# A change to a kernel

A Trainium2 kernel in raw Bass. Each change is traced through the code before it is run; then its result is given, and at the end why.

## The inputs

From the reference program:

~~~python
D_MODEL = 1024
BATCH = 1
SEQ = 256
DEPTH = 2
POOL_WINDOWS = (2, 4, 8, 16)
N_POOL_GROUPS = 4
POOL_GROUP_DIM = 64
POOL_WIDTH = N_POOL_GROUPS * POOL_GROUP_DIM
DIFF_HEADS = 6
DIFF_HEAD_DIM = 64
DIFF_V_DIM = 2 * DIFF_HEAD_DIM
DIFF_QK = 2 * DIFF_HEADS * DIFF_HEAD_DIM
DIFF_WIDTH = DIFF_HEADS * DIFF_V_DIM
DIFF_QBLOCK = 128
CONV_CH = 256
CONV_WIDTH = 31
MOBA_HEADS = 6
MOBA_HEAD_DIM = 128
MOBA_WIDTH = MOBA_HEADS * MOBA_HEAD_DIM
MOBA_BLOCK = 256
MOBA_TOPK = 3
MOBA_QCHUNK = 16
MIX_WIDTH = POOL_WIDTH + DIFF_WIDTH
AB_IN = POOL_WIDTH + 2 * DIFF_QK + DIFF_WIDTH
CD_IN = 2 * CONV_CH + 3 * MOBA_WIDTH
D_FF = -(-8 * D_MODEL // (3 * 256)) * 256
N_AB = (DEPTH + 1) // 2
N_CD = DEPTH // 2
EPS = 1e-6
NEG = -1e30
kernel_name = "hybrid_pool_diffattn_conformer_moba_trunk"
_drawn_inputs = setup_inputs
def setup_inputs(seed: int = 0) -> dict:
    key = jax.random.key(seed)
    ks = jax.random.split(key, 20)
    f32 = jnp.float32
    def nrm(k, shape, s):
        return jax.random.normal(k, shape, f32) * s
    return {
        "x": nrm(ks[0], (BATCH, SEQ, D_MODEL), 1.0),
        "norm_mix_g": 1.0 + nrm(ks[1], (DEPTH, D_MODEL), 0.02),
        "norm_ffn_g": 1.0 + nrm(ks[2], (DEPTH, D_MODEL), 0.02),
        "norm_final_g": 1.0 + nrm(ks[3], (D_MODEL,), 0.02),
        "ab_w_in": nrm(ks[4], (N_AB, D_MODEL, AB_IN), D_MODEL ** -0.5),
        "ab_w_out": nrm(ks[5], (N_AB, MIX_WIDTH, D_MODEL), MIX_WIDTH ** -0.5),
        "pool_w": nrm(ks[6], (N_AB, N_POOL_GROUPS, POOL_GROUP_DIM, POOL_GROUP_DIM), POOL_GROUP_DIM ** -0.5),
        "pool_scale": 1.0 + nrm(ks[7], (N_AB, POOL_WIDTH), 0.02),
        "diff_lambda": nrm(ks[8], (N_AB, 4, DIFF_HEAD_DIM), 0.1),
        "diff_subln_g": 1.0 + nrm(ks[9], (N_AB, DIFF_V_DIM), 0.02),
        "cd_w_in": nrm(ks[10], (N_CD, D_MODEL, CD_IN), D_MODEL ** -0.5),
        "cd_w_out": nrm(ks[11], (N_CD, MIX_WIDTH, D_MODEL), MIX_WIDTH ** -0.5),
        "conv_w": nrm(ks[12], (N_CD, CONV_WIDTH, CONV_CH), CONV_WIDTH ** -0.5),
        "conv_b": nrm(ks[13], (N_CD, CONV_CH), 0.02),
        "conv_ln_g": 1.0 + nrm(ks[14], (N_CD, CONV_CH), 0.02),
        "conv_ln_b": nrm(ks[15], (N_CD, CONV_CH), 0.02),
        "ffn_w_gate": nrm(ks[16], (DEPTH, D_MODEL, D_FF), D_MODEL ** -0.5),
        "ffn_w_up": nrm(ks[17], (DEPTH, D_MODEL, D_FF), D_MODEL ** -0.5),
        "ffn_w_down": nrm(ks[18], (DEPTH, D_FF, D_MODEL), D_FF ** -0.5),
    }
def setup_inputs(seed=0):
    import zlib
    import numpy as np
    out = dict(_drawn_inputs(seed))
    spreads = {}
    factors = {'norm_ffn_g': 3.253,
     'norm_final_g': 3.013,
     'pool_scale': 7.182,
     'diff_subln_g': 3.933,
     'conv_b': 5.781,
     'conv_ln_g': 8.0,
     'conv_ln_b': 8.0}
    for name, (base, spread) in spreads.items():
        noise = np.random.default_rng([zlib.crc32(name.encode()), seed]).standard_normal(out[name].shape)
        drawn = base * np.exp(spread * noise) if base else spread * noise
        out[name] = __import__('jax').numpy.asarray(drawn.astype(out[name].dtype))
    for name, factor in factors.items():
        out[name] = (out[name] * factor).astype(out[name].dtype)
    return out
~~~

## The kernel

This version passes the check below. Parts that the changes do not touch are left out, as marked.

~~~python
import math
from contextlib import ExitStack
import concourse.bass as bass
from concourse import mybir
F32 = mybir.dt.float32
F32R = mybir.dt.float32r
BF16 = mybir.dt.bfloat16
ALU = mybir.AluOpType
ACT = mybir.ActivationFunctionType
AX_X = mybir.AxisListType.X
P = 128
HALVES = 2
# ... lines 13 to 21 left out
PROB_T_BANKS = ((6, 7), (6, 3), (7, 4))
OUT_BANK = (3, 7, 5)
Y_BANK = (3, 7, 6)
def trunk(nc, x, norm_mix_g, norm_ffn_g, norm_final_g, ab_w_in, ab_w_out, pool_w, diff_lambda,
          diff_subln_g, cd_w_in, cd_w_out, channel_params, ffn_w_gate, ffn_w_up, ffn_w_down, out):
    SEQ, D = x.shape
    KC = D // P
    POOL = pool_w.shape[1] * pool_w.shape[0]
    DFF = ffn_w_gate.shape[2]
    TAPS = channel_params.shape[1] - 4
# ... lines 32 to 35 left out
    NCH = DFF // 256
    HALFD = D // 2
    assert SEQ == 2 * P and D == 1024 and DFF % 256 == 0 and POOL == 256 and CONV == 256
    NAT = (4, 5)
    mix0 = [0, NAT[0] + 6 + 4 + 3 * NCH]
    out0 = [mix0[l] + NAT[l] + 6 for l in range(2)]
    ffn0 = [out0[l] + 4 for l in range(2)]
    SLABS = ffn0[1] + 3 * NCH
# ... lines 44 to 53 left out
    with ctx:
        def sb(name, shape, dt=F32):
            return ctx.enter_context(nc.sbuf_tensor(name, shape, dt))
        def sem(name):
            return ctx.enter_context(nc.semaphore(name))
# ... lines 59 to 69 left out
        qT = sb("qT", [P, 2, SEQ])
        kT = sb("kT", [P, 2, 2, SEQ])
        work = sb("work", [P, 12, P])
        probT = sb("probT", [P, 2, 3, P])
        o_sb = sb("o_sb", [P, HALVES, 2, P])
# ... lines 75 to 90 left out
        sums = sb("sums", [P, 8])
        coef = sb("coef", [P, 8])
        rsum = sb("rsum", [P, 8])
# ... lines 94 to 97 left out
        bank = ctx.enter_context(nc.psum_tensor("bank", [P, 8, 512], F32))
# ... lines 99 to 108 left out
        x_loaded = [sem(f"x_loaded{i}") for i in range(HALVES)]
# ... lines 110 to 115 left out
        slab_used = sem("slab_used")
# ... lines 117 to 123 left out
        normed_t = sem("normed_t")
        xt_hi = sem("xt_hi")
        xt_lo = sem("xt_lo")
        nat_done = sem("nat_done")
        nat_copied = sem("nat_copied")
        q_done = sem("q_done")
        q_copied = sem("q_copied")
        k_copied = sem("k_copied")
# ... lines 132 to 135 left out
        prob_t = sem("prob_t")
        probT_a = sem("probT_a")
        probT_b = sem("probT_b")
# ... lines 139 to 144 stand in the diff
        branch_t = sem("branch_t")
        branch_act = sem("branch_act")
        branch_dve = sem("branch_dve")
        branch_lo = sem("branch_lo")
        conv_step = sem("conv_step")
        lam_exp = sem("lam_exp")
        up_done = sem("up_done")
# ... lines 152 to 154 left out
        act_t = sem("act_t")
        at_hi = sem("at_hi")
        at_lo = sem("at_lo")
        acc_done = sem("acc_done")
# ... lines 159 to 168 left out
        def _(sp):
# ... lines 170 to 172 left out
            def load_columns(s, parts, k0, nk, static_slot):
                into_slot(s)
                width = sum(w for _, _, w in parts)
# ... lines 176 to 188 left out
            def load_gain(st):
                g = [norm_mix_g[0:1, :], norm_ffn_g[0:1, :], norm_mix_g[1:2, :], norm_ffn_g[1:2, :],
                     norm_final_g][st]
                if st:
                    sp.wait_ge(normed, 4 * st)
                sp.dma_start(gain[:, :], g.broadcast_to([P, D]))\
                  .then_inc(gain_loaded, 16)
            def load_mix_in(l):
                w = (ab_w_in, cd_w_in)[l]
                s = mix0[l]
# ... lines 199 to 202 left out
                    units = [[(w, 0, POOL), (w, c_v, 256)], two(w, c_v + 256, 512)]
                else:
# ... lines 205 to 210 stand in the diff
                        s += 1
                if l == 1:
# ... lines 213 to 226 left out
            def load_ffn(l):
                def up(i, par):
                    s = up_slab(l, i)
                    for a in range(2):
                        load_columns(s + a, [(ffn_w_gate[l], i * 256, 256), (ffn_w_up[l], i * 256, 256)],
                                     4 * a, 4, par + a)
                def down(i, par):
                    load_rows(down_slab(l, i), ffn_w_down[l], i * 256, par)
                for i in range(2):
                    up(i, up_slab(l, i))
                down(0, down_slab(l, 0))
                with sp.Fori(2, NCH) as i:
# ... lines 239 to 246 stand in the diff
                load_gain(2 * l + 1)
                for o in range(4):
# ... lines 249 to 251 left out
            for half in range(HALVES):
                sp.wait_ge(normed, 16 + 2 * half + 2)
                sp.dma_start(out[half * P:(half + 1) * P, :], h[:, half, :]).then_inc(out_stored, 16)
            sp.wait_ge(out_stored, 16 * HALVES)
# ... lines 256 to 301 left out
        def _(act):
            A = nc.scalar.activation
            def split_hi(s, static_slot=None, turn=None):
# ... lines 305 to 307 left out
                if static_slot is not None or s >= SLOTS:
                    act.wait_ge(slab_used, s - SLOTS + 1)
                A(w_hi[:, t % SLOTS, :], raw[:, t % RAW_SLOTS, :], ACT.Copy).then_inc(hi_ready, 1)
            def split_his(*slabs):
                for s in slabs:
                    if s < SLABS:
                        split_hi(s)
            def norm_squares(st, half):
                for b in range(2):
                    if st == 0:
                        if b == 0:
                            act.wait_ge(x_loaded[half], 16)
                    else:
                        act.wait_ge(h_added, 4 * (st - 1) + 2 * half + b + 1)
                    if b == 1 or half == 1 or st > 0:
                        act.wait_ge(squared, 4 * st + 2 * half + b)
                    A(xn[:, b * HALFD:(b + 1) * HALFD], h[:, half, b * HALFD:(b + 1) * HALFD], ACT.Square,
                      accum_out=sumsq[:, 2 * half + b:2 * half + b + 1]).then_inc(squared, 1)
            def norm_hi(st, half):
                for b in range(2):
                    act.wait_ge(normed_t, 4 * st + 2 * half + b + 1)
# ... lines 329 to 336 stand in the diff
                b0, *b1 = SCORE_BANKS[j]
                act.wait_ge(nmax_ready, g + 1)
                for m in range(maps):
                    A(p0[:, m, :], bank[:, b0, m * P:(m + 1) * P], ACT.Exp, bias=nmax[:, m:m + 1],
                      scale=scale, accum_out=sums[:, m:m + 1])
                for m in range(maps):
                    c = (m % 2) * 256
                    last = A(p1[:, m, :], bank[:, b1[m // 2], c:c + 256], ACT.Exp,
                             bias=nmax[:, 4 + m:5 + m], scale=scale, accum_out=sums[:, 4 + m:5 + m])
# ... lines 346 to 354 stand in the diff
                    last = A(o_sb[:, i // 2, i % 2, :], bank[:, OUT_BANK[j], i * P:(i + 1) * P], ACT.Square,
                             accum_out=osq[:, i:i + 1])
                last.then_inc(o_squared, 1)
            def y_hi_evac(l, j):
                act.wait_ge(y_t, 3 * l + j + 1)
                A(yT_hi[:, :, 2 + 2 * j:4 + 2 * j, :],
                  bank[:, Y_BANK[j], :].rearrange("p (h k t) -> p h k t", h=2, k=2), ACT.Copy).then_inc(y_hi, 1)
            def mix0_act():
                for half in range(HALVES):
                    act.wait_ge(*((nat_done, 1) if half == 0 else (slab_used, 2)))
                    A(u_sb[:, half, :], bank[:, 4, 0:POOL], ACT.Copy)
                    A(v[:, half, 0:256], bank[:, 4, 256:512], ACT.Copy).then_inc(nat_copied, 1)
                    act.wait_ge(*((nat_done, 2) if half == 0 else (slab_used, 4)))
# ... lines 368 to 376 stand in the diff
                    A(dT[:, 2 * i:2 * i + 2, :].rearrange("p g t -> p (g t)"), bank[0:64, 6 + i, :], ACT.Copy)\
# ... lines 378 to 399 stand in the diff
                o_squares(2)
                y_hi_evac(0, 2)
                split_his(17)
            def mix1_act():
                m = mix0[1]
                o = out0[1]
                for half in range(HALVES):
                    act.wait_ge(*((nat_done, 3) if half == 0 else (slab_used, m + 2)))
                    A(tmp_t[:, half, :], bank[:, 4, 256:512], ACT.Tanh, scale=0.5).then_inc(branch_act, 1)
                    act.wait_ge(*((nat_done, 4) if half == 0 else (slab_used, m + 4)))
                    A(v[:, half, 0:512], bank[:, 5, :], ACT.Copy).then_inc(nat_copied, 1)
                act.wait_ge(branch_t, 4)
                A(conv_in[:, :, PAD:PAD + SEQ], bank[:, 6, :].rearrange("p (c t) -> p c t", c=2), ACT.Copy,
                  scale=0.5).then_inc(branch_act, 1)
                split_his(m + 6)
                for half in range(HALVES):
                    act.wait_ge(*((nat_done, 5) if half == 0 else (slab_used, m + 5)))
# ... lines 417 to 438 stand in the diff
                      bias=chan_half[:, c, 1:2], scale=chan_half[:, c, 0:1]).then_inc(branch_act, 1)
                act.wait_ge(branch_dve, BR_CONV_W)
                A(yT_hi[:, :, 0:2, :].rearrange("p h c t -> p c h t"),
                  conv_acc.rearrange("p c (h t) -> p c h t", h=2), ACT.Copy, scale=0.5).then_inc(branch_act, 1)
                split_his(ffn0[1] + 3)
            def ffn_act(l):
                U = 22 * l
                def tanh(i, half, p):
                    if half == 0:
                        act.wait_ge(up_done, NCH * l + i + 1)
                    else:
                        act.wait_ge(slab_used, up_slab(l, i) + 2)
                    A(tmp_t[:, p, :], bank[:, 4 + p, 0:256], ACT.Tanh, scale=0.5).then_inc(tanh_done, 1)
                def at_hi_evac(n, p, ip, half):
                    act.wait_ge(act_t, U + n + 1)
                    A(actT_hi[:, half, 2 * ip:2 * ip + 2, :].rearrange("p k t -> p (k t)"),
                      bank[:, 6 + p, 0:256], ACT.Copy).then_inc(at_hi, 1)
                f = ffn0[l]
                norm_squares(2 * l + 1, 0)
# ... lines 458 to 466 stand in the diff
                split_his(f + 6, f + 7)
                at_hi_evac(1, 1, 1, 0)
                tanh(1, 1, 1)
                at_hi_evac(2, 0, 0, 1)
                def chunk(i, p):
                    s, static = up_slab(l, i) + 3, up_slab(l, 2 + p) + 3
                    def split(a):
                        first = (static + a) // RAW_SLOTS + 1
                        split_hi(s + a, static + a, 16 * LOADS * (i + (first - 2 - p)))
                    split(0)
                    tanh(i, 0, 0)
# ... lines 478 to 515 left out
        def _(dve):
            V = nc.vector
            chain = [0]
            def link(ins):
                chain[0] += 1
                ins.then_inc(dve_chain, 1)
                dve.wait_ge(dve_chain, chain[0])
            def split_lo(s, static=None):
                t = s if static is None else static
# ... lines 525 to 527 left out
            def split_los(*slabs):
                for s in slabs:
# ... lines 530 to 540 stand in the diff
                n = 4 * st + 2 * half
                dve.wait_ge(squared, n + 1)
                link(V.tensor_scalar(meansq[:, half:half + 1], sumsq[:, 2 * half:2 * half + 1],
                                     D * EPS, None, ALU.add))
                dve.wait_ge(squared, n + 2)
                V.tensor_scalar(meansq[:, half:half + 1], meansq[:, half:half + 1],
                                sumsq[:, 2 * half + 1:2 * half + 2], 1.0 / D, ALU.add, ALU.mult)\
                    .then_inc(pow_asked, 1)
                dve.wait_ge(pow_done, pow_no("norm", st, half))
                dve.wait_ge(gain_loaded, 16 * (st + 1))
                for b in range(2):
                    c = slice(b * HALFD, (b + 1) * HALFD)
                    dst = xn[:, c] if st < 4 else h[:, half, c]
                    V.scalar_tensor_tensor(dst, h[:, half, c], rstd[:, half:half + 1], gain[:, c],
                                           ALU.mult, ALU.mult).then_inc(normed, 1)
            def norm_lo(st, half):
                for b in range(2):
                    dve.wait_ge(xt_hi, 4 * st + 2 * half + b + 1)
                    hi = xT_hi[:, half, 4 * b:4 * b + 4, :].rearrange("p k t -> p (k t)")
# ... lines 560 to 569 stand in the diff
                g, maps = 3 * l + j, 4 if l == 0 else 2
                scale = float(64 if l == 0 else 128) ** -0.5
# ... lines 572 to 574 left out
                if maps == 4:
                    V.reduce_max(rmax[:, 4:6], bank[:, b1[0], :].rearrange("p (m k) -> p m k", m=2), AX_X)
                    link(V.reduce_max(rmax[:, 6:8], bank[:, b1[1], :].rearrange("p (m k) -> p m k", m=2), AX_X))
                    V.tensor_scalar(nmax[:, :], rmax[:, :], -scale, None, ALU.mult).then_inc(nmax_ready, 1)
                else:
                    link(V.reduce_max(rmax[:, 4:6], bank[:, b1[0], :].rearrange("p (m k) -> p m k", m=2), AX_X))
                    both = rmax[:, :].rearrange("p (q m) -> p q m", q=2)[:, :, 0:2]
                    V.tensor_scalar(nmax[:, :].rearrange("p (q m) -> p q m", q=2)[:, :, 0:2], both,
                                    -scale, None, ALU.mult).then_inc(nmax_ready, 1)
            def combine(j):
                dve.wait_ge(exp_done, j + 1)
                link(V.reciprocal(rsum[:, :], sums[:, :]))
                link(V.tensor_tensor(rsum[:, :], rsum[:, :], coef[:, :], ALU.mult))
                for q, pq in ((0, p0), (1, p1)):
                    for hd in range(2):
                        last = V.tensor_scalar(pq[:, 2 * hd, :], pq[:, 2 * hd, :],
                                               rsum[:, 4 * q + 2 * hd:4 * q + 2 * hd + 1], None, ALU.mult)
                link(last)
                for q, pq in ((0, p0), (1, p1)):
                    for hd in range(2):
                        last = V.scalar_tensor_tensor(
                            pq[:, 2 * hd, :], pq[:, 2 * hd + 1, :],
                            rsum[:, 4 * q + 2 * hd + 1:4 * q + 2 * hd + 2], pq[:, 2 * hd, :], ALU.mult, ALU.add)
                last.then_inc(probs_ready, 1)
# ... lines 599 to 608 stand in the diff
                dve.wait_ge(o_squared, j + 1)
                V.tensor_scalar(osq[:, :], osq[:, :], 1.0 / HD, EPS, ALU.mult, ALU.add).then_inc(pow_asked, 1)
                dve.wait_ge(pow_done, pow_no("head", j))
# ... lines 612 to 624 stand in the diff
                V.tensor_tensor(yT_lo[:, :, 2 + 2 * j:4 + 2 * j, :],
                                bank[:, Y_BANK[j], :].rearrange("p (h k t) -> p h k t", h=2, k=2),
                                yT_hi[:, :, 2 + 2 * j:4 + 2 * j, :].bitcast(F32), ALU.subtract).then_inc(y_lo, 1)
            def prepare():
                dve.wait_ge(params_loaded, 64)
                prod = lam_in[:, :, :].rearrange("p (a b) n -> p a b n", b=2)
                link(V.tensor_tensor(prod[:, :, 0, :], prod[:, :, 0, :], prod[:, :, 1, :], ALU.mult))
                V.reduce_sum(lam_t[:, 0:2], prod[:, :, 0, :], AX_X).then_inc(lam_exp, 1)
                link(V.memset(coef[:, :], 1.0))
                V.memset(kT[64:P, 0, :, :], 0.0)
                link(V.memset(kT[0:64, 1, :, :], 0.0))
                link(V.tensor_scalar(subg[:, :], subg[:, :], 1.0 - LAM_INIT, None, ALU.mult))
                link(V.tensor_scalar(chan_half[:, :, :], chan[:, :, TAPS + 1:TAPS + 3], 0.5, None, ALU.mult))
            def lambda_coef():
                dve.wait_ge(lam_exp, 2)
                link(V.tensor_scalar(lam_t[:, 0:1], lam_t[:, 3:4], lam_t[:, 2:3], -LAM_INIT,
                                     ALU.subtract, ALU.add))
                odd = coef[:, :].rearrange("p (a b) -> p a b", b=2)[:, :, 1]
                link(V.tensor_scalar(odd, odd, lam_t[:, 0:1], None, ALU.mult))
            def mix0_dve():
                prepare()
# ... lines 646 to 678 stand in the diff
            conv_n = [0]
            def conv(n):
                for _ in range(n):
                    k = conv_n[0]
                    if k >= 2 * TAPS:
                        return
                    tap, c = divmod(k, 2)
                    src = conv_in[:, c, tap:tap + SEQ]
                    w = chan[:, c, tap:tap + 1]
                    if tap == 0:
                        V.tensor_scalar(conv_acc[:, c, :], src, w, chan[:, c, TAPS:TAPS + 1], ALU.mult, ALU.add)\
                            .then_inc(conv_step, 1)
                    else:
                        dve.wait_ge(conv_step, k - 1)
                        V.scalar_tensor_tensor(conv_acc[:, c, :], src, w, conv_acc[:, c, :],
                                               ALU.mult, ALU.add).then_inc(conv_step, 1)
                    conv_n[0] += 1
            def mix1_dve():
                m, o, f = mix0[1], out0[1], ffn0[1]
                V.memset(conv_in[:, :, 0:PAD], 0.0).then_inc(branch_dve, 1)
                for half in range(HALVES):
                    dve.wait_ge(branch_act, 4 + half + 1)
                    V.scalar_tensor_tensor(tmp_a[:, half, :], tmp_t[:, half, :], 1.0, bank[:, 4, 0:256],
                                           ALU.add, ALU.mult).then_inc(branch_dve, 1)
# ... lines 703 to 741 stand in the diff
                link(last)
                for half in range(HALVES):
                    last = V.bn_aggr(mv[:, half, :], stats[:, half, :])
                link(last)
# ... lines 746 to 748 left out
                for half in range(HALVES):
                    last = V.tensor_scalar(tmp_a[:, half, :], bank[:, 7, half * 256:(half + 1) * 256],
                                           mv[:, half, 0:1], rstd[:, 2 + half:3 + half], ALU.subtract, ALU.mult)
                last.then_inc(branch_dve, 1)
                split_los(f + 2)
# ... lines 754 to 759 left out
                V.scalar_tensor_tensor(conv_acc[:, :, :], conv_in[:, :, 0:SEQ], 1.0, conv_acc[:, :, :],
                                       ALU.add, ALU.mult).then_inc(branch_dve, 1)
# ... lines 762 to 767 left out
                last.then_inc(branch_lo, 1)
                split_los(f + 3)
            def ffn_dve(l):
                U = 22 * l
                def activate(n, p):
                    dve.wait_ge(tanh_done, U + n + 1)
                    V.scalar_tensor_tensor(tmp_a[:, p, :], tmp_t[:, p, :], 1.0, bank[:, 4 + p, 0:256],
                                           ALU.add, ALU.mult).then_inc(gated, 1)
                    dve.wait_ge(gated, U + n + 1)
                    V.scalar_tensor_tensor(tmp_a[:, p, :], tmp_a[:, p, :], 0.5, bank[:, 4 + p, 256:512],
                                           ALU.mult, ALU.mult).then_inc(act_ready, 1)
# ... lines 779 to 783 left out
                f = ffn0[l]
                norm_add(2 * l + 1, 0)
                norm_scale(2 * l + 1, 0)
                norm_lo(2 * l + 1, 0)
# ... lines 788 to 796 stand in the diff
                split_los(f + 6, f + 7)
                at_lo_evac(1, 1, 1, 0)
                activate(3, 1)
                at_lo_evac(2, 0, 0, 1)
                def chunk(i, p):
                    s = up_slab(l, i) + 3
                    static = up_slab(l, 2 + p) + 3
                    split_lo(s, static)
                    activate(2 * i, 0)
                    at_lo_evac(2 * i - 1, 1, 1 - p, 1)
                    split_lo(s + 1, static + 1)
                    activate(2 * i + 1, 1)
# ... lines 809 to 840 left out
            split_los(mix0[1] + 5)
            mix1_dve()
            ffn_dve(1)
            for half in range(HALVES):
# ... lines 845 to 847 left out
        def _(pe):
            T = nc.tensor
            def split_product(o, st_hi, st_lo, mv_hi, mv_lo, first, last):
                T.matmul(o, st_hi, mv_lo, start=first, stop=False)
                T.matmul(o, st_hi, mv_hi, start=False, stop=False)
# ... lines 853 to 861 stand in the diff
                    last = split_product(bank[:, b, 0:width], xT_hi[:, half, k, :], xT_lo[:, half, k, :],
                                         hi, lo, k == 0, k == KC - 1)
                    if release and k % per == per - 1:
                        last.then_inc(slab_used, 1)
                if not release:
                    last.then_inc(done, 1)
            def norm_transposes(st, half):
                for b in range(2):
                    pe.wait_ge(normed, 4 * st + 2 * half + b + 1)
                    if half:
                        pe.wait_ge(xt_lo, 4 * st + b + 1)
                    for k in range(4):
                        last = T.transpose(bank[:, 6 + b, k * P:(k + 1) * P], xn[:, (4 * b + k) * P:(4 * b + k + 1) * P],
                                           ident[:, :])
                    last.then_inc(normed_t, 1)
            def x_ready(st, half):
                pe.wait_ge(xt_lo, 4 * st + 2 * half + 2)
            def qk_chunk(l, j):
                s = mix0[l] + NAT[l] + 2 * j
                pe.wait_ge(lo_ready, s + 2)
                for sub in range(4):
                    for k in range(KC):
                        hi, lo = w_part(s + k // 4, (k % 4) * 512 + sub * P, P)
                        last = split_product(bank[:, 4 + sub // 2, (sub % 2) * 256:(sub % 2) * 256 + 256],
                                             hi, lo, xT_hi[:, :, k, :], xT_lo[:, :, k, :], k == 0, k == KC - 1)
                        if sub == 3 and k % 4 == 3:
                            last.then_inc(slab_used, 1)
                    if sub == 1:
                        last.then_inc(q_done, 1)
            def scores(l, j):
# ... lines 892 to 898 stand in the diff
                    sub, parity = divmod(m, 2) if l == 0 else (m, 0)
                    o = bank[:, b0, m * P:(m + 1) * P]
                    T.matmul(o, qT[:, sub, 0:P], kT[:, parity, sub, 0:P], start=True, stop=False)
                    T.matmul(o, ident_b[:, :], mask_b[:, :], start=False, stop=True)
                for m in range(maps):
                    sub, parity = divmod(m, 2) if l == 0 else (m, 0)
                    c = 256 * (m % 2)
                    T.matmul(bank[:, b1[m // 2], c:c + 256], qT[:, sub, P:2 * P], kT[:, parity, sub, :],
# ... lines 907 to 910 left out
            def attend(l, j):
                g = 3 * l + j
                step = 2 if l == 0 else 1
                if l == 0:
                    pe.wait_ge(probs_ready, j + 1)
                else:
                    pe.wait_ge(exp_done, g + 1)
                if j:
                    pe.wait_ge(y_lo, g)
                for hd in range(2):
                    b = PROB_T_BANKS[j][hd]
                    m = step * hd
# ... lines 923 to 930 stand in the diff
                    o = bank[:, OUT_BANK[j], (2 + hd) * P:(3 + hd) * P]
                    T.matmul(o, probT[:, hd, 1, :], v[:, 0, head], start=True, stop=False)
# ... lines 933 to 953 stand in the diff
                    pe.wait_ge(y_lo, 3 * l + k0 // 2)
                else:
                    pe.wait_ge(branch_lo, l + 1)
                rows_product(out0[l] + o, out0[l] + o, half, yT_hi[:, half, k0:k0 + 2, :],
                                    yT_lo[:, half, k0:k0 + 2, :], o == 0, o == 3, half == 1)
            def pool_differences():
                pe.wait_ge(consts, CONSTS_MADE)
                for g in range(4):
                    b, c = 6 + g // 2, 256 * (g % 2)
                    ch = slice(g * 64, (g + 1) * 64)
# ... lines 964 to 968 left out
            def pool_map():
                pe.wait_ge(branch_act, 2)
                for g in range(4):
                    r = slice(64 * (g % 2), 64 * (g % 2) + 64)
# ... lines 973 to 975 left out
            def mix(l):
                st, m = 2 * l, mix0[l]
# ... lines 978 to 985 stand in the diff
                    pe.wait_ge(nat_copied, 1)
                else:
                    pe.wait_ge(branch_dve, 2)
                unit(m, m, 1, 4, release=True, done=nat_done)
                pe.wait_ge(nat_copied, 2 if l == 0 else 5)
                unit(m + 2, m + 2, 1, 5, release=True, done=nat_done)
                if l == 0:
                    pe.wait_ge(nat_copied, 4)
                else:
                    pe.wait_ge(branch_dve, 3)
                    for c in range(2):
                        for half in range(HALVES):
# ... lines 998 to 1000 left out
                    unit(m + 4, m + 4, 0, 4, 256, 1, done=nat_done)
                    pe.wait_ge(nat_copied, 6)
                    unit(m + 4, m + 4, 1, 5, 256, 1, release=True, done=nat_done)
                    pe.wait_ge(nat_copied, 8)
                g = 3 * l
                qk_chunk(l, 0)
# ... lines 1007 to 1030 stand in the diff
                else:
                    pe.wait_ge(conv_step, 2 * TAPS)
                    for half in range(HALVES):
# ... lines 1034 to 1037 left out
                    out_slab(l, 1, 1)
                    y_transposes(l, 2)
                    pe.wait_ge(branch_dve, 4)
                    for c in range(2):
                        for half in range(HALVES):
                            last = T.transpose(bank[:, 4, c * 256 + half * P:c * 256 + (half + 1) * P],
                                               tmp_a[:, half, c * P:(c + 1) * P], ident[:, :])
                    last.then_inc(branch_t, 1)
                    out_slab(l, 2, 0)
# ... lines 1047 to 1063 stand in the diff
                        pe.wait_ge(at_lo, U + n - 1)
                    for k in range(2):
                        last = T.transpose(bank[:, 6 + p, k * P:(k + 1) * P], tmp_a[:, p, k * P:(k + 1) * P],
                                           ident[:, :])
                    last.then_inc(act_t, 1)
                def down(i, n, static, half, ip, first=False, final=False):
                    pe.wait_ge(at_lo, U + n + 1)
                    rows_product(down_slab(l, i), static, half, actT_hi[:, half, 2 * ip:2 * ip + 2, :],
                                        actT_lo[:, half, 2 * ip:2 * ip + 2, :], first, final, half == 1)
                st = 2 * l + 1
# ... lines 1074 to 1083 stand in the diff
                transposes(2, 0)
                down(0, 0, f + 4, 0, 0, first=True)
                down(0, 2, f + 4, 1, 0, first=True)
                def chunk(i, p):
                    su, sd = up_slab(l, 2 + p), down_slab(l, 1 + p)
                    up(i, 0, 2 * i, su)
                    transposes(2 * i - 1, 1)
                    down(i - 1, 2 * i - 2 if in_register(i) else unit_no(i - 1, 0), sd, 0, 1 - p)
                    up(i, 1, 2 * i + 1, su)
# ... lines 1093 to 1098 left out
                up(e, 0, 2 * e, up_slab(l, e))
                transposes(2 * e - 1, 1)
                up(e, 1, 2 * e + 1, up_slab(l, e))
                transposes(2 * e, 0)
                down(e - 1, 2 * e - 2, down_slab(l, e - 1), 0, (e - 1) % 2)
                transposes(2 * e + 1, 1)
# ... lines 1105 to 1112 stand in the diff
                ffn(l)
CONSTS_MADE = 6 + sum(1 + (w - 1) + 2 * 3 for w in POOL_WINDOWS)
# ... lines 1115 to 1139 left out
~~~

## The check

Each version is built for the chip and then run in the instruction-level simulator with its race detector on. The run must end, and the outputs must be finite and agree with the reference within bounds. A version can fail by a data race, a semaphore race, a deadlock, NaN or inf, wrong values, a read of memory that it has not written, or a refusal by the build. The simulator fills memory that was never written with NaN and refuses most reads of bytes that still belong to an earlier tile.

## Change 1, to the kernel above

~~~diff
--- before.py
+++ after.py
@@ -139,6 +139,8 @@
         o_done = sem("o_done")
         o_squared = sem("o_squared")
         o_ready = sem("o_ready")
+        o_scaled = sem("o_scaled")
+        recip_ready = sem("recip_ready")
         y_t = sem("y_t")
         y_hi = sem("y_hi")
         y_lo = sem("y_lo")
@@ -205,6 +207,7 @@
                     units = [[(w, 0, CONV), (w, CONV, CONV)], two(w, c_v, 512)]
                 for u in units:
                     if s == 2:
+                        load_x(1)
                         load_params()
                     for k0 in (0, 4):
                         load_columns(s, u, k0, 4, s)
@@ -239,8 +242,9 @@
                     up(i, up_slab(l, 2))
                     down(i - 1, down_slab(l, 1))
                 down(NCH - 1, down_slab(l, NCH - 1))
-            for half in range(HALVES):
+            def load_x(half):
                 sp.dma_start(h[:, half, :], x[half * P:(half + 1) * P, :]).then_inc(x_loaded[half], 16)
+            load_x(0)
             load_gain(0)
             for l in range(2):
                 load_mix_in(l)
@@ -329,8 +333,13 @@
                     A(xT_hi[:, half, 4 * b:4 * b + 4, :].rearrange("p k t -> p (k t)"), bank[:, 6 + b, :],
                       ACT.Copy).then_inc(xt_hi, 1)
             def q_evac(g):
+                l, j = divmod(g, 3)
                 act.wait_ge(q_done, g + 1)
-                A(qT[:, :, :].rearrange("p s t -> p (s t)"), bank[:, 4, :], ACT.Copy).then_inc(q_copied, 1)
+                last = A(qT[:, :, :].rearrange("p s t -> p (s t)"), bank[:, 4, :], ACT.Copy)
+                if l == 1:
+                    act.wait_ge(slab_used, mix0[l] + NAT[l] + 2 * j + 2)
+                    last = A(kT[:, 0, :, :].rearrange("p s t -> p (s t)"), bank[:, 5, :], ACT.Copy)
+                last.then_inc(q_copied, 1)
             def exps(l, j):
                 g, maps = 3 * l + j, 4 if l == 0 else 2
                 scale = float(64 if l == 0 else 128) ** -0.5
@@ -346,9 +355,18 @@
                 last.then_inc(exp_done, 1)
             def probT_evac(l, j):
                 g = 3 * l + j
-                act.wait_ge(prob_t, 2 * g + 1)
-                A(probT[:, 0, :, :].rearrange("p b q -> p (b q)"), bank[:, PROB_T_BANKS[j][0], 0:3 * P],
-                  ACT.Copy).then_inc(probT_a, 1)
+                for hd in range(1 + l):
+                    act.wait_ge(prob_t, 2 * g + hd + 1)
+                    A(probT[:, hd, :, :].rearrange("p b q -> p (b q)"), bank[:, PROB_T_BANKS[j][hd], 0:3 * P],
+                      ACT.Copy).then_inc(probT_a, 1)
+            def o_scale(j):
+                act.wait_ge(o_done, 3 + j + 1)
+                act.wait_ge(recip_ready, j + 1)
+                for i in range(4):
+                    c = 4 * (i // 2) + i % 2
+                    last = A(o_sb[:, i // 2, i % 2, :], bank[:, OUT_BANK[j], i * P:(i + 1) * P], ACT.Copy,
+                             scale=rsum[:, c:c + 1])
+                last.then_inc(o_scaled, 1)
             def o_squares(j):
                 act.wait_ge(o_done, j + 1)
                 for i in range(4):
@@ -368,9 +386,9 @@
                     A(v[:, half, 256:768], bank[:, 5, :], ACT.Copy).then_inc(nat_copied, 1)
                     if half == 0:
                         split_his(4, 5)
-                split_his(6, 7)
                 act.wait_ge(lam_exp, 1)
                 A(lam_t[:, 2:4], lam_t[:, 0:2], ACT.Exp).then_inc(lam_exp, 1)
+                split_his(6, 7)
                 q_evac(0)
                 for i in range(2):
                     act.wait_ge(branch_t, i + 1)
@@ -378,22 +396,24 @@
                         .then_inc(branch_act, 1)
                 split_his(8, 9)
                 exps(0, 0)
-                split_his(10, 11)
-                q_evac(1)
                 act.wait_ge(branch_t, 3)
                 for c in range(2):
                     A(yT_hi[:, :, c, :], bank[:, 3, c * 256:(c + 1) * 256].rearrange("p (h t) -> p h t", h=2),
                       ACT.Copy, scale=chan[:, c, TAPS + 3:TAPS + 4]).then_inc(branch_act, 1)
+                split_his(10, 11)
+                q_evac(1)
                 probT_evac(0, 0)
                 o_squares(0)
+                split_his(12)
                 exps(0, 1)
-                split_his(12, 13)
+                split_his(13)
                 q_evac(2)
                 y_hi_evac(0, 0)
                 probT_evac(0, 1)
                 o_squares(1)
+                split_his(14)
                 exps(0, 2)
-                split_his(14, 15)
+                split_his(15)
                 y_hi_evac(0, 1)
                 split_his(16)
                 probT_evac(0, 2)
@@ -417,22 +437,28 @@
                     A(v[:, half, 512:768], bank[:, 4 + half, 0:256], ACT.Copy).then_inc(nat_copied, 1)
                 split_his(m + 7, m + 8)
                 q_evac(3)
+                split_his(m + 9)
                 exps(1, 0)
-                split_his(m + 9, m + 10)
+                split_his(m + 10)
                 q_evac(4)
                 probT_evac(1, 0)
+                o_scale(0)
+                split_his(o)
                 exps(1, 1)
-                split_his(o, o + 1)
+                split_his(o + 1)
                 q_evac(5)
                 y_hi_evac(1, 0)
                 probT_evac(1, 1)
+                o_scale(1)
+                split_his(o + 2)
                 exps(1, 2)
-                split_his(o + 2, o + 3)
-                split_his(ffn0[1], ffn0[1] + 1)
+                split_his(o + 3, ffn0[1])
                 y_hi_evac(1, 1)
+                split_his(ffn0[1] + 1)
+                probT_evac(1, 2)
+                o_scale(2)
+                y_hi_evac(1, 2)
                 split_his(ffn0[1] + 2)
-                probT_evac(1, 2)
-                y_hi_evac(1, 2)
                 act.wait_ge(branch_t, 6)
                 for c in range(2):
                     A(conv_in[:, c, 0:SEQ], bank[:, 4, c * 256:(c + 1) * 256], ACT.Tanh,
@@ -458,9 +484,9 @@
                 norm_hi(2 * l + 1, 0)
                 split_his(f + 4)
                 norm_squares(2 * l + 1, 1)
+                tanh(0, 0, 0)
                 norm_hi(2 * l + 1, 1)
                 split_his(f + 5)
-                tanh(0, 0, 0)
                 tanh(1, 0, 1)
                 at_hi_evac(0, 0, 0, 0)
                 tanh(0, 1, 0)
@@ -530,11 +556,11 @@
                     if s < SLABS:
                         split_lo(s)
             def norm_add(st, half):
-                if half == 0:
-                    dve.wait_ge(acc_done, st)
-                else:
-                    dve.wait_ge(slab_used, (ffn0[0], mix0[1], ffn0[1], SLABS)[st - 1])
                 for b in range(2):
+                    if half and b:
+                        dve.wait_ge(slab_used, (ffn0[0], mix0[1], ffn0[1], SLABS)[st - 1])
+                    else:
+                        dve.wait_ge(acc_done, 3 * (st - 1) + 2 * half + b + 1)
                     hp = h[:, half, b * HALFD:(b + 1) * HALFD]
                     V.tensor_tensor(hp, bank[:, 2 * half + b, :], hp, ALU.add).then_inc(h_added, 1)
             def norm_scale(st, half):
@@ -560,10 +586,9 @@
                     lo = xT_lo[:, half, 4 * b:4 * b + 4, :].rearrange("p k t -> p (k t)")
                     V.tensor_tensor(lo, bank[:, 6 + b, :], hi.bitcast(F32), ALU.subtract).then_inc(xt_lo, 1)
             def k_evac(g):
-                l, j = divmod(g, 3)
-                dve.wait_ge(slab_used, mix0[l] + NAT[l] + 2 * j + 2)
-                for i in range(2 if l == 0 else 1):
-                    r = slice(64 * i, 64 * i + 64) if l == 0 else slice(0, P)
+                dve.wait_ge(slab_used, mix0[0] + NAT[0] + 2 * g + 2)
+                for i in range(2):
+                    r = slice(64 * i, 64 * i + 64)
                     last = V.tensor_copy(kT[r, i, :, :].rearrange("p s t -> p (s t)"), bank[r, 5, :])
                 last.then_inc(k_copied, 1)
             def maxima(l, j):
@@ -599,10 +624,9 @@
             def recips(j):
                 dve.wait_ge(exp_done, 3 + j + 1)
                 both = lambda t: t[:, :].rearrange("p (q m) -> p q m", q=2)[:, :, 0:2]
-                link(V.reciprocal(both(rsum), both(sums)))
-            def probT_evac(l, j):
-                g = 3 * l + j
-                dve.wait_ge(prob_t, 2 * g + 2)
+                V.reciprocal(both(rsum), both(sums)).then_inc(recip_ready, 1)
+            def probT_evac(j):
+                dve.wait_ge(prob_t, 2 * j + 2)
                 V.tensor_copy(probT[:, 1, :, :].rearrange("p b q -> p (b q)"),
                               bank[:, PROB_T_BANKS[j][1], 0:3 * P]).then_inc(probT_b, 1)
             def o_norm(j):
@@ -612,13 +636,6 @@
                 for i in range(4):
                     last = V.scalar_tensor_tensor(o_sb[:, i // 2, i % 2, :], bank[:, OUT_BANK[j], i * P:(i + 1) * P],
                                                   osq[:, i:i + 1], subg[:, :], ALU.mult, ALU.mult)
-                last.then_inc(o_ready, 1)
-            def o_scale(j):
-                dve.wait_ge(o_done, 3 + j + 1)
-                for i in range(4):
-                    c = 4 * (i // 2) + i % 2
-                    last = V.tensor_scalar(o_sb[:, i // 2, i % 2, :], bank[:, OUT_BANK[j], i * P:(i + 1) * P],
-                                           rsum[:, c:c + 1], None, ALU.mult)
                 last.then_inc(o_ready, 1)
             def y_lo_evac(l, j):
                 dve.wait_ge(y_hi, 3 * l + j + 1)
@@ -646,33 +663,36 @@
                 split_los(4, 5, 6, 7)
                 lambda_coef()
                 k_evac(0)
-                split_los(8, 9)
+                split_los(8)
                 maxima(0, 0)
-                split_los(10)
+                split_los(9)
                 combine(0)
-                split_los(11)
-                k_evac(1)
                 dve.wait_ge(branch_act, 4)
                 for c in range(2):
                     last = V.scalar_tensor_tensor(
                         yT_lo[:, :, c, :], bank[:, 3, c * 256:(c + 1) * 256].rearrange("p (h t) -> p h t", h=2),
                         chan[:, c, TAPS + 3:TAPS + 4], yT_hi[:, :, c, :].bitcast(F32), ALU.mult, ALU.subtract)
                 last.then_inc(branch_lo, 1)
-                probT_evac(0, 0)
+                split_los(10)
+                k_evac(1)
+                probT_evac(0)
+                split_los(11)
                 o_norm(0)
                 maxima(0, 1)
+                split_los(12)
                 combine(1)
-                split_los(12, 13)
+                split_los(13)
                 k_evac(2)
                 y_lo_evac(0, 0)
-                probT_evac(0, 1)
+                probT_evac(1)
                 o_norm(1)
                 maxima(0, 2)
+                split_los(14)
                 combine(2)
-                split_los(14, 15)
                 y_lo_evac(0, 1)
+                split_los(15)
+                probT_evac(2)
                 split_los(16)
-                probT_evac(0, 2)
                 o_norm(2)
                 y_lo_evac(0, 2)
                 split_los(17)
@@ -703,39 +723,31 @@
                 split_los(m + 6)
                 dve.wait_ge(branch_act, 7)
                 dve.wait_ge(branch_dve, 3)
-                conv(16)
+                conv(20)
                 split_los(m + 7, m + 8)
-                k_evac(3)
-                conv(4)
+                conv(6)
                 maxima(1, 0)
-                conv(4)
                 split_los(m + 9)
                 recips(0)
+                conv(6)
                 split_los(m + 10)
-                k_evac(4)
-                probT_evac(1, 0)
-                conv(3)
-                o_scale(0)
+                conv(6)
+                split_los(o)
                 maxima(1, 1)
                 conv(6)
                 recips(1)
-                split_los(o, o + 1)
-                k_evac(5)
-                conv(8)
+                split_los(o + 1)
+                conv(10)
                 y_lo_evac(1, 0)
-                probT_evac(1, 1)
-                conv(3)
-                o_scale(1)
+                conv(6)
+                split_los(o + 2)
                 maxima(1, 2)
-                split_los(o + 2, o + 3)
-                conv(6)
+                split_los(o + 3)
                 recips(2)
+                conv(2 * TAPS)
                 y_lo_evac(1, 1)
                 split_los(f)
-                conv(2 * TAPS)
-                probT_evac(1, 2)
                 split_los(f + 1)
-                o_scale(2)
                 dve.wait_ge(branch_t, 5)
                 for half in range(HALVES):
                     last = V.bn_stats(stats[:, half, :], bank[:, 7, half * 256:(half + 1) * 256])
@@ -788,9 +800,9 @@
                 split_los(f + 4)
                 norm_add(2 * l + 1, 1)
                 norm_scale(2 * l + 1, 1)
+                activate(0, 0)
                 norm_lo(2 * l + 1, 1)
                 split_los(f + 5)
-                activate(0, 0)
                 activate(1, 1)
                 at_lo_evac(0, 0, 0, 0)
                 activate(2, 0)
@@ -853,9 +865,12 @@
                 return T.matmul(o, st_lo, mv_hi, start=False, stop=last)
             def w_part(s, c0, n):
                 return w_hi[:, slot(s), c0:c0 + n], w_lo[:, slot(s), c0:c0 + n]
-            def unit(s, static, half, b, width=512, slabs=2, release=False, done=None):
+            def unit(s, static, half, b, width=512, slabs=2, release=False, done=None,
+                     midway=None):
                 per = KC // slabs
                 for k in range(KC):
+                    if k == KC // 2 and midway:
+                        midway()
                     if k % per == 0:
                         pe.wait_ge(lo_ready, s + k // per + 1)
                     hi, lo = w_part(static + k // per, (k % per) * width, width)
@@ -892,7 +907,8 @@
                 g, maps = 3 * l + j, 4 if l == 0 else 2
                 b0, *b1 = SCORE_BANKS[j]
                 pe.wait_ge(q_copied, g + 1)
-                pe.wait_ge(k_copied, g + 1)
+                if l == 0:
+                    pe.wait_ge(k_copied, j + 1)
                 if g == 0:
                     pe.wait_ge(consts, 6)
                 for m in range(maps):
@@ -923,8 +939,13 @@
                     for i, src in enumerate((p0[:, m, :], p1[:, m, 0:P], p1[:, m, P:2 * P])):
                         last = T.transpose(bank[:, b, i * P:(i + 1) * P], src, ident[:, :])
                     last.then_inc(prob_t, 1)
+                if g == 0:
+                    pe.wait_ge(branch_lo, 1)
                 for hd in range(2):
-                    pe.wait_ge((probT_a, probT_b)[hd], g + 1)
+                    if l == 0:
+                        pe.wait_ge((probT_a, probT_b)[hd], j + 1)
+                    else:
+                        pe.wait_ge(probT_a, 3 + 2 * j + hd + 1)
                     head = slice((2 * j + hd) * P, (2 * j + hd + 1) * P)
                     o = bank[:, OUT_BANK[j], hd * P:(hd + 1) * P]
                     T.matmul(o, probT[:, hd, 0, :], v[:, 0, head], start=True, stop=True)
@@ -933,21 +954,21 @@
                     last = T.matmul(o, probT[:, hd, 2, :], v[:, 1, head], start=False, stop=True)
                 last.then_inc(o_done, 1)
             def y_transposes(l, j):
-                pe.wait_ge(o_ready, 3 * l + j + 1)
+                pe.wait_ge(o_ready if l == 0 else o_scaled, j + 1)
                 for i in range(4):
                     last = T.transpose(bank[:, Y_BANK[j], i * P:(i + 1) * P], o_sb[:, i // 2, i % 2, :], ident[:, :])
                 last.then_inc(y_t, 1)
             def rows_product(s, static, half, act_hi, act_lo, first, last_slab, release):
                 pe.wait_ge(lo_ready, s + 1)
-                for k in range(2):
-                    for b in range(2):
+                for b in range(2):
+                    for k in range(2):
                         hi, lo = w_part(static, k * D + b * HALFD, HALFD)
                         last = split_product(bank[:, 2 * half + b, :], act_hi[:, k, :], act_lo[:, k, :],
                                              hi, lo, first and k == 0, last_slab and k == 1)
+                    if last_slab and not (release and b):
+                        last.then_inc(acc_done, 1)
                 if release:
                     last.then_inc(slab_used, 1)
-                elif last_slab:
-                    last.then_inc(acc_done, 1)
             def out_slab(l, o, half):
                 k0 = OUT_ROWS[l][o]
                 if k0:
@@ -978,8 +999,7 @@
                 norm_transposes(st, 0)
                 x_ready(st, 0)
                 unit(m, m, 0, 4, done=nat_done)
-                unit(m + 2, m + 2, 0, 5, done=nat_done)
-                norm_transposes(st, 1)
+                unit(m + 2, m + 2, 0, 5, done=nat_done, midway=lambda: norm_transposes(st, 1))
                 x_ready(st, 1)
                 n = 4 * l
                 if l == 0:
@@ -1007,24 +1027,24 @@
                 if l == 0:
                     pool_differences()
                 scores(l, 0)
-                qk_chunk(l, 1)
                 if l == 0:
                     pool_map()
-                attend_first(l, 0)
+                qk_chunk(l, 1)
+                attend(l, 0)
                 scores(l, 1)
                 qk_chunk(l, 2)
                 y_transposes(l, 0)
-                attend_first(l, 1)
+                attend(l, 1)
                 scores(l, 2)
                 out_slab(l, 0, 0)
                 out_slab(l, 0, 1)
                 y_transposes(l, 1)
                 out_slab(l, 1, 0)
-                attend_first(l, 2)
+                attend(l, 2)
                 if l == 0:
                     out_slab(l, 2, 0)
+                    out_slab(l, 1, 1)
                     y_transposes(l, 2)
-                    out_slab(l, 1, 1)
                     out_slab(l, 3, 0)
                     out_slab(l, 2, 1)
                     out_slab(l, 3, 1)
@@ -1047,17 +1067,13 @@
                     out_slab(l, 2, 1)
                     out_slab(l, 3, 0)
                     out_slab(l, 3, 1)
-            def attend_first(l, j):
-                if l == 0 and j == 0:
-                    pe.wait_ge(branch_lo, 1)
-                attend(l, j)
             def ffn(l):
                 U, f = 22 * l, ffn0[l]
-                def up(i, half, n, static):
+                def up(i, half, n, static, midway=None):
                     if in_register(n) or n >= 2:
                         pe.wait_ge(act_ready, U + n - 1)
                     unit(up_slab(l, i), static, half, 4 + (half if in_register(i) or i >= 2 else i),
-                         release=half == 1, done=up_done)
+                         release=half == 1, done=up_done, midway=midway)
                 def transposes(n, p):
                     pe.wait_ge(act_ready, U + n + 1)
                     if in_register(n) or n >= 2:
@@ -1074,10 +1090,9 @@
                 norm_transposes(st, 0)
                 x_ready(st, 0)
                 up(0, 0, 0, f)
-                up(1, 0, 1, f + 2)
-                norm_transposes(st, 1)
+                up(1, 0, 1, f + 2, midway=lambda: norm_transposes(st, 1))
+                transposes(0, 0)
                 x_ready(st, 1)
-                transposes_first(transposes)
                 up(0, 1, 2, f)
                 transposes(1, 1)
                 up(1, 1, 3, f + 2)
@@ -1105,8 +1120,6 @@
                 down(e, 2 * e, down_slab(l, e), 0, e % 2, final=True)
                 down(e - 1, 2 * e - 1, down_slab(l, e - 1), 1, (e - 1) % 2)
                 down(e, 2 * e + 1, down_slab(l, e), 1, e % 2, final=True)
-            def transposes_first(transposes):
-                transposes(0, 0)
             pe.wait_ge(consts, 3)
             for l in range(2):
                 mix(l)
~~~

### Trace

1. Hunks in diff order.
 - New semaphores `o_scaled`, `recip_ready`.
 - SP: `load_x(1)` moves into `load_mix_in` at slab 2.
 - ACT: `q_evac` also copies bank 5 to `kT` in layer 1. `probT_evac` takes both heads in layer 1. New `o_scale` reads `rsum` and writes `o_sb`. Splits, the lambda Exp, pool copies and `tanh(0, 0, 0)` move.
 - DVE: `norm_add` waits on finer `acc_done` counts. `k_evac` and `probT_evac` serve layer 0 only. `recips` signals `recip_ready`. `o_scale` goes. Convolution and splits are reordered, and `activate(0, 0)` moves ahead of `norm_lo(.., 1)`.
 - PE: `unit` gains `midway`. Waits change in `scores`, `attend` and `y_transposes`. `rows_product` swaps its loops. `pool_map` goes before `qk_chunk(l, 1)`. In `ffn`, `transposes(0, 0)` goes before `x_ready(st, 1)`.

2. Is `load_x` defined when `load_mix_in` calls it? The def and `load_x(0)` run before the loop `load_mix_in(l)`, in the same function. The `else` branch's unit loop must not load x again at layer 1: there `s` starts at `mix0[1]`, so `s == 2` is false. x half 1 loads once, and `norm_squares(0, 1)` waits `x_loaded[1]`. Sound.

3. `q_evac` in layer 1: for j=0 it waits `slab_used` at m+5+0+2 = m+7. `qk_chunk` used slabs m+5 and m+6, so bank 5 is complete. For j=1 the target is m+9. The single increment sits on the `kT` copy; ScalarE is a strict FIFO per the Trainium skill's PSUM page, so `q_copied` covers the `qT` copy too. Could `kT` be overwritten under `scores(1, 0)`? `q_done` 5 comes from `qk_chunk(1, 1)`, issued after those matmuls, and the Trainium skill's TensorE page says matmuls complete in program order. Layer 0 still waits `k_copied` j+1 = 1, 2, 3 against three `k_evac` calls.

4. `o_scale(j)`: who writes `rsum` first? `V.reciprocal(both(rsum), both(sums)).then_inc(recip_ready, 1)` does, and ACT waits j+1. Columns read are c = 0, 1, 4, 5, exactly what `both` selects. Can `recips(1)` overwrite `rsum` under `o_scale(0)`? It waits `exp_done` 5, raised by `exps(1, 1)` after `o_scale(0)` on ACT. Can `exps(1, 1)` overwrite `sums` too soon? It waits `nmax_ready` 5 from `maxima(1, 1)`, which follows `recips(0)` on DVE. `o_sb` reuse is covered: `o_done` for j=1 follows `y_transposes(1, 0)` on PE.

5. `attend` counts. Layer 0 gives `probT_a` 3 increments; layer 1 gives two per j. Waits are 3+2j+hd+1 = 4, 5 / 6, 7 / 8, 9, matching. `branch_lo` 1 is now awaited after the transposes to banks 6 and 7, but before the matmul into `OUT_BANK[0]` = 3. The bank 3 pool result is therefore read first, and banks 6 and 7 were drained before `pool_map` by its `branch_act` 2.

6. Layer 1 moves `conv(2 * TAPS)` before `y_lo_evac(1, 1)`, so `conv_step` no longer implies that bank 7 has been read. `attend(1, 2)` has `pe.wait_ge(y_lo, g)` with g = 5, so PE cannot reach the later convolution transposes before that evacuation.

7. `rows_product`: on the last slab, half 0 increments `acc_done` at b=0 and b=1, and half 1 at b=0; the last one goes to `slab_used`. That is three per stage. `norm_add` waits 3(st-1)+1, +2, +3, which fit st=1 (1, 2, 3) through st=4 (10, 11, 12). Each bank still begins with k=0 and `start=True`.

8. Moved splits against the waits: ACT split 12 precedes `exps(0, 1)`, while DVE split 12 precedes `combine(1)`; the hi part does not need that combine. Split `o` on ACT follows `o_scale(0)`, whose `recip_ready` precedes DVE's split `o`. No cycle shows. `SLOTS` is left out; PE's releases in these stretches do not hang on the later exps.

9. `midway` in the mixer: `norm_transposes(st, 1)` writes banks 6 and 7 halfway through a unit accumulating in bank 5. `x_ready(st, 1)` still follows before `unit(m, m, 1, 4, ...)`, so `xT_hi` and `xT_lo` are ready.

10. In `ffn`, take l=0: st=1, U=0. PE runs `up(0, 0, 0, f)`, then `up(1, 0, 1, f + 2)` with `norm_transposes(1, 1)` at k=4. Its b=0 pass writes bank 6 columns 0 to 511, and `normed_t` 4·1+2+1 = 7 follows. ACT `norm_hi(1, 1)` and DVE `norm_lo(1, 1)` must read this bank, the latter by `V.tensor_tensor(lo, bank[:, 6 + b, :], hi.bitcast(F32), ALU.subtract)`.

11. Next on PE is `transposes(0, 0)`, writing `bank[:, 6 + p, k * P:(k + 1) * P]` with p=0: bank 6, columns 0 to 255, the same bytes. Is it held until the readers finish? Its wait is `act_ready` 1. The guard `in_register(n) or n >= 2` adds no `at_lo` wait for n=0. `x_ready(1, 1)`, i.e. `xt_lo` 4+2+2 = 8, now stands after it; it stood before it in the old order.

12. Does `act_ready` 1 imply those reads through DVE's order? DVE now issues `norm_scale(.., 1)`, `activate(0, 0)`, `norm_lo(.., 1)`. `activate` needs `tanh_done` 1, and ACT issues `tanh(0, 0, 0)` before `norm_hi(.., 1)`. That tanh needs only `up_done` 1 from `up(0, 0)`. So `act_ready` can rise before either reader has touched bank 6.

13. Does another PE wait order it? Inside the midway, `xt_lo` 4·1+b+1 = 5 and 6 concerns half 0. After it, at k=4, `lo_ready` f+4 concerns slab f+3, split before the FFN. Neither covers the half-1 reads. The remaining 12 matmuls of `up(1, 0)` only give time; they are no dependency.

14. The conflict is a TensorE write to bank 6 against ScalarE and VectorE reads of the same columns and partitions. The Trainium skill's PSUM page says such same-bank, same-quadrant access from two engines is not arbitrated by the hardware. It recurs at l=1.

15. Ranking: no deadlock or illegal operand turned up. The unordered bank 6 overwrite exists on every build and is met in the first FFN, before any output check. Wrong values could follow it if the overwrite lands early. The forecast is a data race, which the race detector should report first.

Verdict before the run: it fails with a data race (chance of passing: 4 in 100).

### Result

The version failed with a data race.

~~~text
PsumBankConflict: PSUM bank conflict (core 0): Activation READ(bank) and the earlier PE WRITE(bank) both use PSUM bank 6, partitions 0-31, and nothing orders them: the earlier instruction is PE instruction #670 and engine Activation is only synchronized with PE instructions through #652.
Prior Instruction I-2576 :  PE Matmult out=[dt.float32@bank_set+3200:[[4096, 128], [1, 128]]] in=[dt.float32@ident_set:[[128, 128], [1, 128]], dt.float32@work_set+640:[[1536, 128], [1, 128]]] start_tensor_calc=True stop_tensor_calc=True is_transpose=True tile_size=(128, 128) tile_position=(0, 0)  update:S[act_t]++1
Current Instruction I-616 : ACT Activation wait:S[normed_t]>=7 out=[dt.float32r@xT_hi_set+1024:[[2048, 128], [1, 512]]] in=[dt.float32@bank_set+3072:[[4096, 128], [1, 512]], 0, 1, 0] func=ActivationFunctionType.Copy  update:S[xt_hi]++1
~~~

## Trying a fix

Steps 10 to 12 found it: `normed_t` 7 releases the Activation read at `bank_set+3072`, and PE #670, the `act_t` transpose at +3200, shares bank 6; Activation knows PE only through #652. The repair must make `transposes(0, 0)` wait for the half-1 readers; `x_ready(st, 1)` supplies that.

~~~diff
--- before.py
+++ after.py
@@ -1092,6 +1092,6 @@
                 up(0, 0, 0, f)
                 up(1, 0, 1, f + 2, midway=lambda: norm_transposes(st, 1))
+                x_ready(st, 1)
                 transposes(0, 0)
-                x_ready(st, 1)
                 up(0, 1, 2, f)
                 transposes(1, 1)
~~~

`x_ready(st, 1)` waits for `xt_lo` 8 at l=0 and 16 at l=1, raised after DVE reads bank 7 and, through `xt_hi`, after ACT's copies, so both readers precede the activation transpose. No deadlock appears: `tanh(0, 0, 0)` and `activate(0, 0)` need only the first `up`, and the norm transposes are already issued. All counts stay. The remaining risk is a later fault hidden by this one, among left-out bank assignments or slot waits. Chance of passing: 88 in 100.

The patched version passed the check.

The run confirms that `x_ready(st, 1)` before `transposes(0, 0)` removes the report and that no hidden fault or deadlock shows in the simulator; the patched version was not run on a chip. The patch cures the fault at both layers. It gives up the overlap of `transposes(0, 0)` with the half-1 evacuation, one reordered line of the change, and keeps the rest. `transposes(1, 1)`, which writes bank 7, already stands after that wait.

## Why change 1 failed

The deciding rule comes from the message and the Trainium skill's PSUM page: PE may write into a quadrant of a bank that other engines read only when something orders the write and those reads, one before the other, directly or through other waits that imply the order; here the write has to come after the half-1 reads. Before the change two things protected these lines: `x_ready(st, 1)` stood before the call, and `activate(0, 0)` followed `norm_lo` on DVE, so `act_ready` 1 implied both reads. Change 1 took both away.

A run on a chip could go wrong, since nothing orders the two: an early overwrite feeds wrong columns to `xT_hi` and `xT_lo`, and the same page says that same-bank, same-quadrant overlap between two engines is not arbitrated and raises `PSUM_COLLISION` (not run).

The trace in hindsight. The forecast before the run was right, and by the reported cause: steps 10 to 13 name the writer, the bank, both readers and the missing wait. Recounted, `xt_lo` 8 for half 1 against 5 and 6 for half 0, `lo_ready` f+4 for slab f+3, and 4 · 3 = 12 remaining matmuls all hold. The message names the ScalarE read; the VectorE read in step 10 is exposed by the same missing wait.

Step 8 leans on `SLOTS`, which is left out; the patched version keeps the same split order, so its result settles that doubt for the simulator, as it does for the other closed doubts in steps 2 to 7 and 9.

To carry over. When an instruction is moved ahead of the evacuation of a PSUM bank, or a PE wait is moved behind a write, recheck every PE write to that bank: the semaphore it waits for may have implied the evacuation only through the old order on ACT and DVE. Some wait before the write must still imply, directly or through the order of another engine, that the last reader of those partitions has finished.
